# A change to a kernel

A Trainium2 kernel in Tile. Each change is traced through the code before it is run; then its result is given, and at the end why.

## The inputs

From the reference program:

~~~python
D_MODEL = 1024
BATCH = 1
SEQ = 1024
DEPTH = 1
GRID_W = 64
CTX_LEN = 256
ATT_HEADS = 16
ATT_KV_HEADS = 4
ATT_HEAD_DIM = 64
ATT_GROUP = ATT_HEADS // ATT_KV_HEADS
WINDOW = 128
ATT_BLOCK = 128
ROPE_BASE = 10000.0
ATT_SCALE = ATT_HEAD_DIM ** -0.5
ML_HEADS = 4
ML_QK_DIM = 128
ML_V_DIM = 256
ML_CHUNK = 128
D_FF = 2816
CONV_W = 3
EPS = 1e-6
NEG_INF = -1e30
ATT_Q_W = ATT_HEADS * ATT_HEAD_DIM
ATT_KV_W = ATT_KV_HEADS * ATT_HEAD_DIM
ML_QK_W = ML_HEADS * ML_QK_DIM
ML_V_W = ML_HEADS * ML_V_DIM
ML_GATE_W = 2 * 2 * ML_HEADS
IN_SPLITS = (ATT_Q_W, ATT_KV_W, ATT_KV_W, ML_QK_W, ML_QK_W, ML_V_W, ML_V_W, ML_GATE_W, D_MODEL, D_MODEL)
IN_W = ATT_Q_W + 2 * ATT_KV_W + 2 * ML_QK_W + 2 * ML_V_W + ML_GATE_W + 2 * D_MODEL
kernel_name = "hybrid_mlstm_swa_dit_layer"
_drawn_inputs = setup_inputs
def setup_inputs(seed: int = 0) -> dict:
    key = jax.random.key(seed)
    ks = jax.random.split(key, 24)
    f32 = jnp.float32
    def nrm(k, shape, scale):
        return jax.random.normal(k, shape, f32) * scale
    gate_offset = jnp.array([0.0, 3.0], f32).reshape(1, 1, 2, 1)
    return {
        "x": nrm(ks[0], (BATCH, SEQ, D_MODEL), 1.0),
        "c": nrm(ks[1], (BATCH, D_MODEL), 1.0),
        "ctx": nrm(ks[2], (BATCH, CTX_LEN, D_MODEL), 1.0),
        "c_ctx": nrm(ks[3], (D_MODEL,), 1.0),
        "w_mod": nrm(ks[4], (DEPTH, D_MODEL, 6 * D_MODEL), 0.5 * D_MODEL ** -0.5),
        "b_mod": nrm(ks[5], (DEPTH, 6 * D_MODEL), 0.02),
        "norm1_w": 1.0 + nrm(ks[6], (DEPTH, D_MODEL), 0.02),
        "w_in": nrm(ks[7], (DEPTH, D_MODEL, IN_W), D_MODEL ** -0.5),
        "q_norm_w": 1.0 + nrm(ks[8], (DEPTH, ATT_HEAD_DIM), 0.02),
        "k_norm_w": 1.0 + nrm(ks[9], (DEPTH, ATT_HEAD_DIM), 0.02),
        "attn_sink": nrm(ks[10], (DEPTH, ATT_HEADS), 0.5),
        "ml_gate_b": gate_offset + nrm(ks[11], (DEPTH, 2, 2, ML_HEADS), 0.3),
        "ml_norm_w": 1.0 + nrm(ks[12], (DEPTH, ML_V_W), 0.02),
        "w_branch_att": nrm(ks[13], (DEPTH, ATT_Q_W, D_MODEL), ATT_Q_W ** -0.5),
        "w_branch_ml": nrm(ks[14], (DEPTH, ML_V_W, D_MODEL), ML_V_W ** -0.5),
        "w_out": nrm(ks[15], (DEPTH, D_MODEL, D_MODEL), D_MODEL ** -0.5),
        "norm2_w": 1.0 + nrm(ks[16], (DEPTH, D_MODEL), 0.02),
        "w_up": nrm(ks[17], (DEPTH, D_MODEL, 2 * D_FF), D_MODEL ** -0.5),
        "conv_w": nrm(ks[18], (DEPTH, CONV_W, 2 * D_FF), CONV_W ** -0.5),
        "conv_b": nrm(ks[19], (DEPTH, 2 * D_FF), 0.02),
        "w_down": nrm(ks[20], (DEPTH, D_FF, D_MODEL), D_FF ** -0.5),
    }
def setup_inputs(seed=0):
    import zlib
    import numpy as np
    out = dict(_drawn_inputs(seed))
    spreads = {}
    factors = {'ctx': 4.151,
     'b_mod': 2.872,
     'norm1_w': 8.0,
     'q_norm_w': 8.0,
     'k_norm_w': 8.0,
     'attn_sink': 8.0,
     'ml_norm_w': 33.067,
     'norm2_w': 8.0,
     'conv_b': 8.0}
    for name, (base, spread) in spreads.items():
        noise = np.random.default_rng([zlib.crc32(name.encode()), seed]).standard_normal(out[name].shape)
        drawn = base * np.exp(spread * noise) if base else spread * noise
        out[name] = jnp.asarray(drawn.astype(out[name].dtype))
    for name, factor in factors.items():
        out[name] = (out[name] * factor).astype(out[name].dtype)
    return out
~~~

## The kernel

This version passes the check below. Parts that the changes do not touch are left out, as marked.

~~~python
import math
from contextlib import ExitStack
import concourse.bass as bass
import concourse.tile as tile
from concourse import mybir
from concourse._compat import with_exitstack
F32 = mybir.dt.float32
F32R = mybir.dt.float32r
AF = mybir.ActivationFunctionType
ALU = mybir.AluOpType
AX = mybir.AxisListType
PSUM = bass.MemoryType.PSUM
DRAM = bass.MemoryType.DRAM
P = 128
D = 1024
L = 1024
NCTX = 256
NT = NCTX + L
KT = D // P
NB = L // P
NCB = NCTX // P
# ... lines 22 to 30 left out
NFC = DFF // P
# ... lines 32 to 37 left out
def split_from(nc, hi, lo, src, eng="v"):
    copy_act(nc, hi, src)
    (nc.vector if eng == "v" else nc.gpsimd).tensor_tensor(lo, src, hi.bitcast(F32), op=ALU.subtract)
class Weights:
    def __init__(self, nc, tc, ctx, width, bufs, raw_bufs, name):
# ... lines 43 to 48 left out
        self.lp = ctx.enter_context(tc.tile_pool(name=f"{name}_l", bufs=bufs, reuse_waits="tile"))
    def pair(self, src, n, block=None):
        nc = self.nc
        self.n += 1
        i = self.n
        if block is None:
            raw = self.rp.tile([P, 2, self.W], F32, tag="raw", name=f"{self.name}r{i}")[:, :, :n]
        else:
            raw = block(f"{self.name}b{i}")[:, : 2 * n].rearrange("p (k c) -> p k c", k=2)
        nc.sync.dma_start(raw, src)
        h = self.hp.tile([P, 2, self.W], F32R, tag="h", name=f"{self.name}h{i}")[:, :, :n]
        lo = self.lp.tile([P, 2, self.W], F32R, tag="l", name=f"{self.name}l{i}")[:, :, :n]
        split_from(nc, h, lo, raw)
        return h, lo
    def load(self, src, n, block=None):
        out = []
        for k2 in range(KT // 2):
            h, lo = self.pair(src[:, 2 * k2 : 2 * k2 + 2, :], n, block)
            for j in range(2):
                out.append((h[:, j], lo[:, j]))
        return out
def mm3(nc, ps, lhs, rhs, ls, rs, start=True, stop=True):
# ... lines 71 to 80 left out
def layer_kernel(ctx: ExitStack, tc: tile.TileContext, A: dict, out: bass.AP, dbg=None):
    nc = tc.nc
    dbg = dbg or {}
    cp = ctx.enter_context(tc.tile_pool(name="cp", bufs=1, reuse_waits="tile"))
    dr = ctx.enter_context(tc.tile_pool(name="dr", bufs=1, space=DRAM, reuse_waits="tile"))
    ident = cp.tile([P, P], F32, name="ident")
    nc.sync.dma_start(ident, A["ident"])
# ... lines 88 to 95 left out
    mods = cp.tile([P, 4, KT], F32, name="mods")
    m2 = cp.tile([P, 3, KT], F32, name="m2")
    g_d = [dr.tile([1, D], F32, name=f"g{i}_d") for i in range(2)]
    sil = cp.tile([P, KT, 2], F32, name="sil")
    psx = ExitStack()
    ps1 = psx.enter_context(tc.tile_pool(name="ps_mm", bufs=2, space=PSUM, reuse_waits="tile"))
    pst = psx.enter_context(tc.tile_pool(name="ps_tp", bufs=3, space=PSUM, reuse_waits="tile"))
# ... lines 103 to 106 left out
    hH = [hp.tile([P, L], F32R, name=f"hH{k}") for k in range(KT)]
    hL = [hp.tile([P, L], F32R, name=f"hL{k}") for k in range(KT)]
    hT = list(zip(hH, hL))
    gtile = hp.tile([P, NBLK, 16], F32, name="gtile")
    gb = hp.tile([P, 16], F32, name="gb")
    def mm_tile(name):
        return ps1.tile([P, 512], F32, tag="mm", name=name)
    def fl_tile(name):
        return ps1.tile([P, 512], F32, tag="fl", name=name, bufs=1)
    def tp_tile(name):
        return pst.tile([P, 512], F32, tag="tp", name=name)
    def s_tile(name):
        return pss.tile([P, 1024], F32, tag="s", name=name)
    kx_d = dr.tile([NCB, P, MLH * DQK], F32, name="kx_d")
    vx_d = dr.tile([NCB, P, MLH * DV], F32, name="vx_d")
    E = Ctx()
    E.__dict__.update(
        nc=nc, tc=tc, A=A, ident=ident, expo=expo, vecT=vecT, mods=mods, m2=m2, g_d=g_d, wmod={}, hT=hT, gtile=gtile, gb=gb, dr=dr, out=out,
        attT_d=attT_d, mlT_d=mlT_d, sga_d=sga_d, sgm_d=sgm_d, kx_d=kx_d, vx_d=vx_d, sil3=sil, sil=sil[:, :, 0], dbg=dbg,
        mm_tile=mm_tile, fl_tile=fl_tile, tp_tile=tp_tile, s_tile=s_tile, psx_s=psx_s,
    )
    E.wts = Weights(nc, tc, ph1, 400, 5, 2, "w1")
    with ExitStack() as st:
        at = attention_setup(E, st)
        stage_startup(E, at)
        if "hT" in dbg:
            for k in range(KT):
                nc.sync.dma_start(dbg["hT"][0, k * P : (k + 1) * P], hH[k].bitcast(F32))
                nc.sync.dma_start(dbg["hT"][1, k * P : (k + 1) * P], hL[k].bitcast(F32))
        if dbg.get("stop") != "hT":
            stage_attention(E, st, at)
# ... lines 138 to 142 left out
    if dbg.get("stop") in ("hT", "att"):
# ... lines 144 to 157 left out
def dump(nc, tc, src, dst):
    with tc.tile_pool(name="dump", bufs=2, reuse_waits="tile") as dp:
# ... lines 160 to 163 left out
def mod_product(E, pool, n):
    nc, (i, k) = E.nc, divmod(n, KT)
    q, o = i // 2, i % 2 * 4
    if k == 0:
        E.macc = pool.tile([P, 512], F32, tag="macc", name=f"macc{i}", bufs=1)
    ws, bufs = E.wmod, 1 if q < 3 else 3
    for m in range(n, min(n + bufs, 48 if q < 3 else 64)):
        if m not in ws:
            ws[m] = pool.tile([P, 512], F32, tag="wmod", name=f"wmb{m}", bufs=bufs)
            nc.sync.dma_start(ws[m], E.A["w_modB"][m // KT][:, m % KT])
    w = ws.pop(n)
    if k == 0:
        nc.vector.tensor_scalar(E.macc, w, E.sil[:, 0:1], None, op0=ALU.mult)
    else:
        nc.vector.scalar_tensor_tensor(E.macc, w, E.sil[:, k : k + 1], E.macc, op0=ALU.mult, op1=ALU.add)
    if k < KT - 1:
        return
    ps = E.tp_tile(f"ms{i}")
    for j in range(4):
        nc.tensor.matmul(ps[:, j : j + 1], E.macc[:, j * P : (j + 1) * P], E.expo[:, 0:1], start=True, stop=True)
    b0 = 32 + (2 + q) * KT + o
    nc.vector.scalar_tensor_tensor(
        E.m2[:, q % 3, o : o + 4], ps[:, :4], -2.0, E.vecT[:, b0 : b0 + 4], op0=ALU.mult, op1=ALU.add
    )
    if i in (1, 7):
        pg = E.tp_tile(f"gT{q}")
        nc.tensor.transpose(pg[:KT, :P], E.m2[:, 0], E.ident)
        row = pool.tile([P, 512], F32, tag="wmod", name=f"grow{q}", bufs=bufs)[:KT, :P]
        nc.vector.tensor_copy(row, pg[:KT, :P])
        nc.sync.dma_start(E.g_d[q // 3].rearrange("o (k c) -> (o k) c", c=P), row)
def attention_setup(E, st):
    nc, tc, A = E.nc, E.tc, E.A
    ap = st.enter_context(tc.tile_pool(name="at1", bufs=1, reuse_waits="tile"))
    at = Ctx()
    maskA = ap.tile([P, 640], F32, name="maskA")
    mask7 = ap.tile([P, 512], F32, name="mask7")
    nsink = ap.tile([P, 16], F32, name="nsink")
    sink = ap.tile([P, 16], F32, name="sink")
    qw = ap.tile([P, 2, HD], F32, name="qw")
    TA = [ap.tile([P, NB, HD], F32, name=f"TA{i}") for i in range(2)]
    TB = [ap.tile([P, NB, HD], F32, name=f"TB{i}") for i in range(2)]
    def constants():
        nc.sync.dma_start(qw[:, 0], A["q_norm_w"].to_broadcast([P, HD]))
        nc.sync.dma_start(qw[:, 1], A["k_norm_w"].to_broadcast([P, HD]))
    def tables(cs):
        nc.sync.dma_start(cs, A["rope"].rearrange("(b p) c -> p b c", p=P))
        nc.sync.dma_start(sink, A["sink"].to_broadcast([P, 16]))
        nc.sync.dma_start(E.gb, A["gate_b"].to_broadcast([P, 16]))
        nc.sync.dma_start(maskA, A["maskA"])
        nc.sync.dma_start(mask7, A["mask7"])
        nc.gpsimd.tensor_scalar(nsink, sink, -1.0, 1.0, op0=ALU.mult, op1=ALU.mult)
        cosb, sinb = cs[:, :, 0:32], cs[:, :, 32:64]
        for i in range(2):
            w1 = qw[:, i, None, 0:32].to_broadcast([P, NB, 32])
            w2 = qw[:, i, None, 32:64].to_broadcast([P, NB, 32])
            nc.gpsimd.tensor_tensor(TA[i][:, :, 0:32], cosb, w1, op=ALU.mult)
            nc.gpsimd.tensor_tensor(TA[i][:, :, 32:64], cosb, w2, op=ALU.mult)
            nc.vector.scalar_tensor_tensor(TB[i][:, :, 0:32], sinb, -1.0, w2, op0=ALU.mult, op1=ALU.mult)
            nc.gpsimd.tensor_tensor(TB[i][:, :, 32:64], sinb, w1, op=ALU.mult)
    KcA = ap.tile([P, NKV, NCTX], F32R, name="KcA")
    KcB = ap.tile([P, NKV, NCTX], F32R, name="KcB")
    Vc = ap.tile([P, NCB, NKV, P], F32R, name="Vc")
    at.__dict__.update(maskA=maskA, mask7=mask7, nsink=nsink, sink=sink, qw=qw, TA=TA, TB=TB, KcA=KcA, KcB=KcB, Vc=Vc, constants=constants, tables=tables)
    return at
def stage_startup(E, at):
    nc, tc, A, ident, expo, vecT, mods = E.nc, E.tc, E.A, E.ident, E.expo, E.vecT, E.mods
    mm_tile, tp_tile, s_tile, wts = E.mm_tile, E.tp_tile, E.s_tile, E.wts
    H = KT // 2
    with ExitStack() as st:
        sp = st.enter_context(tc.tile_pool(name="st1", bufs=1, reuse_waits="tile"))
        wp = st.enter_context(tc.tile_pool(name="stw", bufs=2, reuse_waits="tile"))
        xp = st.enter_context(tc.tile_pool(name="stx", bufs=11, reuse_waits="tile"))
        def block(name):
            return xp.tile([P, D], F32, tag="x", name=name)
        rows = sp.tile([P, 2, P], F32, name="vrows")
        nc.sync.dma_start(rows, A["vecs"].rearrange("(a p) c -> p a c", p=P))
        pv = tp_tile("pv")
        for a in range(2):
            nc.tensor.transpose(pv[:, a * P : (a + 1) * P], rows[:, a], ident)
        nc.vector.tensor_copy(vecT, pv[:, :256])
        sil = E.sil3
        nc.scalar.activation(
            sil.rearrange("p k c -> p c k"), vecT[:, 0:16].rearrange("p (c k) -> p c k", c=2), AF.Silu
        )
        ss = sp.tile([P, NBLK], F32, name="ss")
        rs = sp.tile([P, NBLK], F32, name="rs")
        def load(i):
            t = block(f"x{i}")
            src = A["ctx"][i * P : (i + 1) * P] if i < NCB else A["x"][(i - NCB) * P : (i - NCB + 1) * P]
            nc.sync.dma_start(t, src)
            return t
        def norm(i, t):
            junk = wp.tile([P, D], F32, tag="junk", name=f"xj{i}", bufs=1)
            nc.scalar.activation(junk, t, AF.Square, accum_out=ss[:, i : i + 1])
# ... lines 258 to 273 stand in the diff
                nc.vector.tensor_tensor(mods[:, 2 + c, ks], pTv[:, 0, c], bT[:, 0, ks], op=ALU.add)
                nc.vector.scalar_tensor_tensor(mods[:, c, ks], pTv[:, 1, c], 1.0, bT[:, 1, ks], op0=ALU.add, op1=ALU.add)
                nc.vector.tensor_tensor(mods[:, c, ks], mods[:, c, ks], vecT[:, 16 + H * i : 16 + H * i + H], op=ALU.mult)
        def modulated(c, k, hi, lo, src, nm):
            w = hi.shape[1]
            f = sp.tile([P, 512], F32, tag="hf", name=f"hf{nm}", bufs=3)[:, :w]
            nc.scalar.activation(f, src, AF.Identity, bias=mods[:, 2 + c, k : k + 1], scale=mods[:, c, k : k + 1])
            split_from(nc, hi, lo, f)
        hc = [[sp.tile([P, NCTX], F32R, name=f"hc{x}{k}") for x in "HL"] for k in range(KT)]
        xc = []
        def turn_context(k2):
            pt = tp_tile(f"xct{k2}")
            for j in range(2):
                for c in range(NCB):
                    k = 2 * k2 + j
                    nc.tensor.transpose(
                        pt[:, (2 * j + c) * P : (2 * j + c + 1) * P], xc[c][:, k * P : (k + 1) * P], ident
                    )
            return pt
        def context(k2, pt):
# ... lines 294 to 321 stand in the diff
            kh = kk[:, : 2 * w].rearrange("p (h r d) -> p h r d", r=2, d=HD)
            kv = kf.rearrange("p (h d) -> p h d", d=HD)
            for r in range(2):
                copy_act(nc, kh[:, :, r].bitcast(F32R), kv)
            kl = wp.tile([P, 512], F32, tag="kl", name=f"kl{name}", bufs=1)
            kl4 = kl[:, : 2 * w].rearrange("p (h r d) -> p h r d", r=2, d=HD)
            for r in range(2):
                nc.vector.tensor_tensor(kl4[:, :, r].bitcast(F32R), kv, kh[:, :, r], op=ALU.subtract)
            return kk, kl
        def both(ps, w, n, ks):
            for k in ks:
                for c in range(NCB):
                    mm3(nc, ps[c][:, :n], hc[k : k + 2], w[k : k + 2], sl(c * P, P), sl(0, n), k == 0, k == KT - 2)
        X = {}
        def latent(t, k):
            pt = tp_tile(f"xt{t}_{k}")
            for c in range(4):
                nc.tensor.transpose(pt[:, c * P : (c + 1) * P], X[4 * t + c][:, k * P : (k + 1) * P], ident)
            hi, lo = E.hT[k]
            ts = sl(t * 512, 512)
            modulated(0, k, hi[:, ts], lo[:, ts], pt, f"{t}_{k}")
        pieces = [(t, k) for t in range(2) for k in range(KT)]
        def latents(n):
            for _ in range(min(n, len(pieces))):
                t, k = pieces.pop(0)
                if k == 0:
# ... lines 348 to 361 stand in the diff
            nc.vector.tensor_tensor(at.Vc[:, c, :, HD:P], pv, at.Vc[:, c, :, 0:HD].bitcast(F32), op=ALU.subtract)
        def context_keys():
            for c in range(NCB):
                ps = pkc[c]
                sq = wp.tile([P, 256], F32, tag="sq", name=f"sqc{c}", bufs=1)
                nc.scalar.activation(sq, ps[:, :256], AF.Square)
                rstd = wp.tile([P, 4], F32, tag="ssc", name=f"ssc{c}", bufs=2)
                nc.vector.tensor_reduce(rstd, sq.rearrange("p (h d) -> p h d", d=HD), axis=AX.X, op=ALU.add)
                nc.gpsimd.tensor_scalar(rstd, rstd, 1.0 / HD, EPS, op0=ALU.mult, op1=ALU.add)
                nc.gpsimd.tensor_tensor(rstd, rstd, expo[:, :4], op=ALU.pow)
                kf = wp.tile([P, 256], F32, tag="qf", name=f"kcf{c}", bufs=2)
                kv4 = kf.rearrange("p (h d) -> p h d", d=HD)
                nc.vector.tensor_tensor(
                    kv4, ps[:, :256].rearrange("p (h d) -> p h d", d=HD), rstd[:, :, None].to_broadcast([P, NKV, HD]), op=ALU.mult
                )
                nc.vector.tensor_tensor(kv4, kv4, at.qw[:, 1, None, :].to_broadcast([P, NKV, HD]), op=ALU.mult)
                kk, kl = k_stack(kf, NKV, f"c{c}")
                for src, dst in ((kk, at.KcA), (kl, at.KcB)):
                    pt = tp_tile(f"kct{c}")
                    for h in range(NKV):
                        nc.tensor.transpose(pt[:, h * P : (h + 1) * P], src[:, h * P : (h + 1) * P], ident)
                    copy_act(nc, dst[:, :, c * P : (c + 1) * P], pt.rearrange("p (h t) -> p h t", h=NKV))
        cs = sp.tile([P, NB, HD], F32, name="cs")
        for i in range(4):
            if i % 2:
                ps2 = s_tile(f"cx{i}")
                pcx = [ps2[:, c * 512 : (c + 1) * 512] for c in range(NCB)]
            else:
                pcx = [mm_tile(f"cx{i}_{c}") for c in range(NCB)]
            w = []
            for k in range(0, KT, 2):
                h, lo = wts.pair(A["w_cx"][i][:, k : k + 2, :], 388, block)
                w += [(h[:, j], lo[:, j]) for j in range(2)]
                both(pcx, w + [None] * (KT - len(w)), 388, (k,))
                latents(1)
                if i == 1 and k < 4:
                    for c in range(2 * k, 2 * k + 4, 2):
                        X[4 + c // 2] = load(NCB + 4 + c // 2)
            if i == 2:
                at.tables(cs)
            if i == 0:
                context_keys()
            for c in range(NCB):
                ps = pcx[c]
                kvx = wp.tile([P, 388], F32, tag="kvx", name=f"kvx{i}_{c}", bufs=3)
                a, z = i * 388, (i + 1) * 388
                mk, mv = min(max(512 - a, 0), 388), min(1536 - a, 388)
                if mk > 0:
                    copy_act(nc, kvx[:, :mk], ps[:, :mk], scale=DQK ** -0.5)
                    nc.sync.dma_start(E.kx_d[c][:, a : a + mk], kvx[:, :mk])
                if mk < mv:
                    nc.vector.tensor_copy(kvx[:, mk:mv], ps[:, mk:mv])
                    nc.sync.dma_start(E.vx_d[c][:, a + mk - 512 : a + mv - 512], kvx[:, mk:mv])
                if mv < 388:
                    nc.vector.tensor_tensor(E.gtile[:, c], ps[:, mv:388], E.gb, op=ALU.add)
def stage_attention(E, st, at):
    nc, tc, A, ident, expo, hT, wts, vecT = E.nc, E.tc, E.A, E.ident, E.expo, E.hT, E.wts, E.vecT
    mm_tile, tp_tile, s_tile, attT_d = E.mm_tile, E.tp_tile, E.s_tile, E.attT_d
    maskA, mask7, nsink, sink, TA, TB = at.maskA, at.mask7, at.nsink, at.sink, at.TA, at.TB
    KcA, KcB, Vc = at.KcA, at.KcB, at.Vc
    kp = st.enter_context(tc.tile_pool(name="atk", bufs=2, reuse_waits="tile"))
    wp = st.enter_context(tc.tile_pool(name="atw", bufs=2, reuse_waits="tile"))
    pp = st.enter_context(tc.tile_pool(name="atp", bufs=4, reuse_waits="tile"))
    fp = st.enter_context(tc.tile_pool(name="atf", bufs=2, reuse_waits="tile"))
    dp = st.enter_context(tc.tile_pool(name="atm", bufs=1, reuse_waits="tile"))
    G = {}
    S1, S2, S3, S4 = {}, {}, {}, {}
    def proj(g, b):
        if b == 0:
            G[g] = dict(
                w=wts.load(A["w_att0"] if g == 0 else A["w_att"][g - 1], 400 if g == 0 else 384),
                KA=kp.tile([P, L], F32R, tag="KA", name=f"KA{g}"),
                KB=kp.tile([P, L], F32R, tag="KB", name=f"KB{g}"),
                V=kp.tile([P, NB, P], F32R, tag="V", name=f"V{g}"),
            )
        n = f"{g}_{b}"
        ps = mm_tile(f"pq{n}")
        wn = 400 if g == 0 else 384
        mm3(nc, ps[:, :wn], hT, G[g]["w"], sl(b * P, P), sl(0, wn))
        if g == 0:
            nc.vector.tensor_tensor(E.gtile[:, NCB + b], ps[:, 384:400], E.gb, op=ALU.add)
# ... lines 443 to 454 left out
        for i, (o, nh) in enumerate(((0, 4), (256, 1))):
# ... lines 456 to 466 left out
    def stacks(g, b):
# ... lines 468 to 471 left out
        pt = tp_tile(f"qt{n}")
        for i in range(2):
            nc.tensor.transpose(pt[:, i * P : (i + 1) * P], qf[:, i * P : (i + 1) * P], ident)
        nc.tensor.transpose(pt[:, 256:384], kf.rearrange("p r d -> p (r d)"), ident)
        QT = wp.tile([P, 512], F32R, tag="QT", name=f"QT{n}", bufs=3)
        Q4 = QT.rearrange("p (i r t) -> p r i t", i=2, r=2)
        pq = pt[:, 0:256].rearrange("p (i t) -> p i t", i=2)
        halves = slice(0, HD), slice(HD, P)
        for r in range(2):
            hi, lo = halves[r], halves[1 - r]
            copy_act(nc, Q4[hi, r], pq[hi])
            nc.vector.tensor_tensor(Q4[lo, r], pq[hi], Q4[hi, r].bitcast(F32), op=ALU.subtract)
        ts = sl(b * P, P)
        copy_act(nc, G[g]["KA"][:, ts], pt[:, 256:384])
        nc.vector.tensor_tensor(G[g]["KB"][:, ts], pt[:, 256:384], G[g]["KA"][:, ts].bitcast(F32), op=ALU.subtract)
        S2[(g, b)] = (QT, ss)
    def scores(g, b):
# ... lines 489 to 492 left out
        W = nl + NCTX
# ... lines 494 to 498 left out
        for h in range(4):
            ps = s_tile(f"s{n}_{h}")
# ... lines 501 to 505 left out
            pm = pp.tile([P, 640], F32, tag="P", name=f"P{n}_{h}", bufs=8)
            hh = 4 * g + h
            nc.vector.tensor_tensor_reduce(
                pm[:, :W], ps[:, off : off + W], mask[:, :W], scale=ss[:, h : h + 1], scalar=nsink[:, hh : hh + 1],
                op0=ALU.add, op1=ALU.min, accum_out=st4[:, h : h + 1],
            )
            nc.scalar.activation(
                pm[:, :W], pm[:, :W], AF.Exp, bias=st4[:, h : h + 1], scale=-1.0, accum_out=st4[:, 4 + h : 5 + h]
            )
            Ps.append(pm)
# ... lines 516 to 522 left out
    def pv(g, b):
        n = f"{g}_{b}"
        Ps, b0, b1 = S3.pop((g, b))
        nk = b1 - b0 + NCB
        po = mm_tile(f"po{n}")
# ... lines 528 to 533 left out
        for kb in range(nk):
            pt = tp_tile(f"pt{n}_{kb}")
            for h in range(4):
                nc.tensor.transpose(pt[:, h * P : (h + 1) * P], Ps[h][:, kb * P : (kb + 1) * P], ident)
            ph = pp.tile([P, 512], F32R, tag="ph", name=f"ph{n}_{kb}", bufs=3)
            plo = pp.tile([P, 512], F32R, tag="pl", name=f"pl{n}_{kb}", bufs=3)
            split_from(nc, ph, plo, pt)
            parts.append((ph, plo))
# ... lines 542 to 553 left out
    def filler(n):
        c, t = n // 2, n % 2
        if t == 0:
            fh = fp.tile([P, KT, P], F32R, tag="fh", name=f"fh{c}")
            fl = fp.tile([P, KT, P], F32R, tag="fl", name=f"fl{c}")
            for i in range(2):
                raw = wts.rp.tile([P, 2, 400], F32, tag="raw", name=f"fr{c}_{i}").rearrange("p a b -> p (a b)")
                raw = raw[:, :512].rearrange("p (k c) -> p k c", c=P)
                nc.sync.dma_start(raw, A["w_g"][c][:, 4 * i : 4 * i + 4, :])
                split_from(nc, fh[:, 4 * i : 4 * i + 4], fl[:, 4 * i : 4 * i + 4], raw)
            FW[c] = [(fh[:, k], fl[:, k]) for k in range(KT)]
        ps = E.fl_tile(f"g{c}_{t}")
        mm3(nc, ps, FW[c], hT, sl(0, P), sl(t * 512, 512))
# ... lines 567 to 585 left out
def stage_mlstm(E, st):
    nc, tc, A, ident, expo, hT, wts, dr = E.nc, E.tc, E.A, E.ident, E.expo, E.hT, E.wts, E.dr
    mm_tile, tp_tile, s_tile, mlT_d, gtile = E.mm_tile, E.tp_tile, E.s_tile, E.mlT_d, E.gtile
# ... lines 589 to 606 left out
    H = {}
    def orders(h):
        f = list(range(NBLK))
        bk = [1, 0] + list(range(NBLK - 1, NCB - 1, -1))
        return [(0, f), (1, bk)] if h % 2 == 0 else [(1, bk), (0, f)]
    def v_tiles(h, j, src):
# ... lines 613 to 616 left out
        split_from(nc, vh[:, 0:DV], vl[:, 0:DV], src)
        return vh, vl
    def proj_kv(h):
        w = wts.load(A["w_ml"][h], 384)
        ks, vs = [None] * NBLK, [None] * NBLK
        for j in orders(h)[0][1]:
            k = kp.tile([P, DQK], F32, tag="k", name=f"k{h}_{j}")
            if j < NCB:
# ... lines 625 to 628 left out
            else:
                ps = mm_tile(f"kv{h}_{j}")
                mm3(nc, ps[:, :384], hT, w, sl((j - NCB) * P, P), sl(0, 384))
# ... lines 632 to 634 left out
        H[h] = dict(k=ks, V=vs)
    def proj_q(h):
        w = wts.load(A["w_mlqo"][h], 384)
        H[h]["wqo"] = w
        qT = []
        for t in range(2):
            ps = mm_tile(f"q{h}_{t}")
            mm3(nc, ps, w, hT, sl(0, DQK), sl(t * 512, 512))
            qh, ql = b512(f"qh{h}_{t}"), b512(f"ql{h}_{t}")
            split_from(nc, qh, ql, ps)
            qT.append((qh, ql))
        H[h]["qT"] = qT
    def trans_k(h):
        kT = []
        for t in range(2):
            pt = tp_tile(f"kT{h}_{t}")
            for c in range(4):
                nc.tensor.transpose(pt[:, c * P : (c + 1) * P], H[h]["k"][NCB + 4 * t + c], ident)
            kh, kl = b512(f"kh{h}_{t}"), b512(f"kl{h}_{t}")
            split_from(nc, kh, kl, pt)
            kT.append((kh, kl))
        H[h]["kT"] = kT
    def proj_o(h):
        w = H[h]["wqo"]
        sgs = [rp.tile([P, 4, DV], F32, tag="sg", name=f"sg{h}_{t}", bufs=2) for t in range(2)]
        for cc in range(NB) if h % 2 else range(NB - 1, -1, -1):
            ps = mm_tile(f"mo{h}_{cc}")
            mm3(nc, ps[:, :DV], hT, w, sl(cc * P, P), sl(DQK, DV))
            fn = AF.Sigmoid if h == MLH - 1 else AF.Copy
            nc.scalar.activation(sgs[cc // 4][:, cc % 4], ps[:, :DV], fn)
        H[h]["sg"] = sgs
    GC = {}
    def gate_math():
        with ExitStack() as s2:
            gp = s2.enter_context(tc.tile_pool(name="gt", bufs=1, reuse_waits="tile"))
# ... lines 670 to 691 left out
            def place(dst, src_of):
# ... lines 693 to 696 left out
                nc.vector.tensor_copy(b3[:, :, 1::-1], src_of(1, 0, NCB))
                nc.vector.tensor_copy(b3[:, :, NBLK - 1 : NCB - 1 : -1], src_of(1, NCB, NBLK))
# ... lines 699 to 701 left out
            def to_rows(src, name):
                pt = tp_tile(f"gT{name}")
                nc.tensor.transpose(pt[:, :P], src, ident)
                o = t128(name)
                nc.vector.tensor_copy(o[0:64], pt[0:64, :P])
                nc.vector.tensor_copy(o[64:128], pt[64:128, P - 1 :: -1] if False else pt[64:128, 0:P][:, ::-1])
# ... lines 708 to 714 left out
            pr = tp_tile("grow")
            nc.tensor.transpose(pr[0:1, 0:P], b[:, P - 1 : P], ident)
            nc.tensor.transpose(pr[0:1, P : 2 * P], ml[:, P - 1 : P], ident)
            row = gp.tile([1, 3 * P], F32, name="grow_s")
            nc.vector.tensor_copy(row[:, 0 : 2 * P], pr[0:1, 0 : 2 * P])
            mrow = gp.tile([1, P], F32, name="gmrow")
            nc.vector.memset(mrow, 0.0)
            sc = gp.tile([1, 16], F32, name="gsc")
            for d in range(2):
                for h in range(4):
# ... lines 725 to 729 left out
                    nc.vector.tensor_copy(mrow[:, o + 1 : o + NBLK], sc[:, 0 : NBLK - 1])
            pc = tp_tile("gcol")
            nc.tensor.matmul(pc[:, 0:1], mrow, ones[0:1, 0:1], start=True, stop=True)
# ... lines 733 to 745 left out
            nc.vector.tensor_scalar(dg, ident, wI[:, P - 1 : P], None, op0=ALU.mult)
            pd = tp_tile("gdec")
# ... lines 748 to 759 left out
            pcs = tp_tile("gcols")
            for i, (nm, src) in enumerate((("g", g), ("wI", wI), ("wK", wK), ("em", em))):
                nc.tensor.transpose(pcs[:, i * P : (i + 1) * P], nat(src, f"gn{nm}"), ident)
                cols[nm] = i * P
            call = mp.tile([P, 512], F32, name="gcall")
            nc.vector.tensor_copy(call, pcs)
            GC.update(u_d=u_d, dec=dec, col=lambda nm, r: call[:, cols[nm] + r : cols[nm] + r + 1])
    def rowidx(d, h, c):
        if d == 0:
            j = c
        else:
            j = (NCB - 1 - c) if c < NCB else NCB + (NBLK - 1 - c)
        return d * 64 + h * NBLK + j
    def core(h):
        hd = H[h]
# ... lines 775 to 778 left out
        for t in range(2):
            pS = mm_tile(f"S{h}_{t}")
            for c in range(4):
                mm3(nc, pS[:, c * P : (c + 1) * P], [kT[t]], [qT[t]], sl(c * P, P), sl(c * P, P))
            for d in range(2):
                u = wp.tile([P, 4, P], F32, tag="ub", name=f"ub{h}_{t}_{d}", bufs=2)
                tt = t if d == 0 else 1 - t
                r0 = d * 64 + h * NBLK + NCB + 4 * tt
# ... lines 787 to 792 left out
                for c in range(4):
                    r = rowidx(d, h, NCB + 4 * t + c)
# ... lines 795 to 798 left out
                split_from(nc, sh, slo, Dm)
# ... lines 800 to 803 left out
        def update(d, i, c):
            r = rowidx(d, h, c)
            nm = f"{h}_{d}_{i}"
            kh = wp.tile([P, DQK], F32R, tag="kwh", name=f"kwh{nm}", bufs=3)
            kl = wp.tile([P, DQK], F32R, tag="kwl", name=f"kwl{nm}", bufs=3)
# ... lines 809 to 811 left out
            pd = psd.tile([P, 512], F32, tag="d", name=f"dC{nm}")
            mm3(nc, pd[:, :DVA], [(kh, kl)], [VA[c]], sl(0, P), sl(0, DVA))
            if i == 0:
                Cs[d] = wp.tile([P, DVA], F32, tag=f"C{d}", name=f"C{nm}", bufs=1)
# ... lines 816 to 820 left out
            if i >= NCB - 1:
                ch = wp.tile([P, DVA], F32R, tag=f"CH{d}", name=f"CH{nm}", bufs=3)
                cl = wp.tile([P, DVA], F32R, tag=f"CL{d}", name=f"CL{nm}", bufs=3)
                split_from(nc, ch, cl, Cs[d])
                CHL[d][i + 1] = (ch, cl)
        def output(d, i, c, first):
            r = rowidx(d, h, c)
            nm = f"{h}_{d}_{i}"
            cc = c - NCB
            t, o = cc // 4, (cc % 4) * P
            ps = tp_tile(f"o{nm}")
            mm3(nc, ps[:, :DVA], [SD[d][t]], [VA[c]], sl(o, P), sl(0, DVA))
            pi = tp_tile(f"i{nm}")
            mm3(nc, pi[:, :DVA], [qT[t]], [CHL[d].pop(i)], sl(o, P), sl(0, DVA))
            num = wp.tile([P, 260], F32, tag="num", name=f"nm{nm}", bufs=3)
# ... lines 836 to 848 left out
        for i in range(NBLK):
# ... lines 850 to 852 left out
            if i >= NCB:
# ... lines 854 to 859 left out
    def readout(h):
        hf, sgs = H[h]["hf"], H[h]["sg"]
# ... lines 862 to 873 left out
    def turn(h):
        hf = H[h]["hf"]
        for t in halves(h):
            for v in range(2):
                pt = tp_tile(f"mt{h}_{t}_{v}")
                for c in range(4):
                    nc.tensor.transpose(pt[:, c * P : (c + 1) * P], hf[:, 4 * t + c, v * P : (v + 1) * P], ident)
                o = rp.tile([P, 512], F32, tag="mo", name=f"mo{h}_{t}_{v}", bufs=2)
                nc.scalar.activation(o, pt, AF.Copy, scale=mlw[:, 2 * h + v : 2 * h + v + 1])
# ... lines 883 to 900 left out
def stage_tail(E, st):
    nc, tc, A, ident, expo, vecT, dr, out, dbg = E.nc, E.tc, E.A, E.ident, E.expo, E.vecT, E.dr, E.out, E.dbg
    attT_d, mlT_d, sga_d, sgm_d = E.attT_d, E.mlT_d, E.sga_d, E.sgm_d
    mm_tile, tp_tile, s_tile = E.mm_tile, E.tp_tile, E.s_tile
# ... lines 905 to 910 left out
    xts.append(left("xt6", 8))
# ... lines 912 to 916 left out
    def load_w(src, nm, gate=None):
        out = []
        for k4 in range(2):
            raw = rawp.tile([P, 4, 512], F32, tag="raw", name=f"{nm}r{k4}")
            for k2 in range(2):
                E.lastw = nc.sync.dma_start(raw[:, 2 * k2 : 2 * k2 + 2], src[:, 4 * k4 + 2 * k2 : 4 * k4 + 2 * k2 + 2, :])
            for k2 in range(2):
                if gate is not None:
                    two = raw[:, 2 * k2 : 2 * k2 + 2]
                    nc.vector.tensor_tensor(two, two, gate[:, None, :].to_broadcast([P, 2, 512]), op=ALU.mult)
                h, lo = op4(f"{nm}h{k4}_{k2}"), op4(f"{nm}l{k4}_{k2}")
                split_from(nc, h, lo, raw[:, 2 * k2 : 2 * k2 + 2].rearrange("p k c -> p (k c)"))
                for j in range(2):
                    out.append((h[:, j * 512 : (j + 1) * 512], lo[:, j * 512 : (j + 1) * 512]))
# ... lines 931 to 934 left out
    gp = sM.enter_context(tc.tile_pool(name="tlg", bufs=1, reuse_waits="tile"))
# ... lines 936 to 941 left out
    def load_T(src, nm, pools, ts=(0, 1), r=None):
        r = r or [[], []]
        for t in ts:
            for k in range(KT):
                if nm == "aT" and t == 0 and k >= 4:
                    if k % 2 == 0:
                        two = op4(f"{nm}r{k}_{t}", F32)
                    raw = two[:, k % 2 * 512 : k % 2 * 512 + 512]
                else:
                    raw = op2(f"{nm}r{k}_{t}", F32)
                E.last = nc.sync.dma_start(raw, src[k * P : (k + 1) * P, t * 512 : (t + 1) * 512])
                hl = [x512(f"{nm}{x}{k}_{t}", pool=pools[t][k // 4]) for x in "hl"]
                split_from(nc, hl[0], hl[1], raw)
                r[t].append(hl)
# ... lines 956 to 959 left out
    tiles = [(n, t, c) for n in range(2) for t in range(2) for c in range(4)]
# ... lines 961 to 964 left out
    def ahead(pool, src, tag, nm, bufs):
        got, todo = {}, list(range(16))
        def take(i):
            while todo and todo[0] <= i + 3:
                j = todo.pop(0)
                got[j] = pool.tile([P, 512], F32, tag=tag, name=f"{nm}{j}", bufs=bufs)
# ... lines 971 to 980 left out
    def ml_load(q):
        if q in range(16):
            raws[q] = op2(f"mTr{q}", F32)
            nc.sync.dma_start(raws[q], mlT_d[q % KT * P : (q % KT + 1) * P, q // KT * 512 : (q // KT + 1) * 512])
    def ml_split(q):
        if q in raws:
            hl = [x512(f"mT{x}{q}", pool=3 + q // 4) for x in "hl"]
            split_from(nc, *hl, raws[q])
            mT[q // KT].append(hl)
    for i, (n, t, c) in enumerate(tiles):
# ... lines 991 to 994 left out
        ps = mm_tile(f"ya{i}")
# ... lines 996 to 1003 left out
        if i == 11:
            with tc.issue_after(sto.ins):
                wm = load_w(A["w_bm"][0], "wbm0")
    def norm_factors():
        nc.vector.scalar_tensor_tensor(m2[:, 1], m2[:, 1], 1.0, vecT[:, V_N2 : V_N2 + KT], op0=ALU.add, op1=ALU.mult)
        nc.vector.tensor_scalar(m2[:, 1], m2[:, 1], float(D) ** 0.5, None, op0=ALU.mult)
    w = wm
# ... lines 1011 to 1014 left out
    yT = [[None] * KT, [None] * KT]
    gate, first = ahead(gp, sgm_d, "sg", "sgm", 6), ahead(mp, y1_d, "y1", "y1", 4)
    for i, (n, t, c) in enumerate(tiles):
# ... lines 1018 to 1020 left out
        ps = mm_tile(f"ym{i}")
# ... lines 1022 to 1026 left out
        split_from(nc, yh, yl, sg)
# ... lines 1028 to 1037 left out
    def project(n, b, w):
        ps = mm_tile(f"op{n}_{b}")
        mm3(nc, ps, yT[b // 4], w, sl((b % 4) * P, P), sl(0, 512))
        half = acc[b][:, n * 512 : (n + 1) * 512]
        nc.vector.tensor_tensor(half, ps, half, op=ALU.add)
# ... lines 1043 to 1053 left out
    H = KT // 2
    B = {}
    homes = dict(b11=5, b21=6, t2=4, t1=0, b22=1, t3=2, t4=3)
    def put(m, k, src, s=slice(0, 512)):
        if B.setdefault(m, [None] * H)[k] is None:
            B[m][k] = [x512(f"{m}{x}{k}", pool=homes[m]) for x in "hl"]
        split_from(nc, *[o[:, s] for o in B[m][k]], src)
    def affine(f, pt, k):
        nc.scalar.activation(f, pt, AF.Identity, bias=m2[:, 0, k : k + 1], scale=m2[:, 1, k : k + 1])
    def raw0(k):
        return acc[k // 2][:, (k % 2) * 512 : (k % 2 + 1) * 512]
    def first_half(k0):
        for k in range(k0, k0 + H):
            pt = tp_tile(f"x2t{k}")
            for c in range(4):
                nc.tensor.transpose(pt[:, c * P : (c + 1) * P], xs[c][k // 4][:, (k % 4) * P : (k % 4 + 1) * P], ident)
            affine(raw0(k), pt, k)
            put("b11" if k < H else "b21", k % H, raw0(k))
    RAW, t2r = [[], []], g1b.rearrange("p (k t) -> p k t", k=H)
    cols = slice(0, 256), slice(256, 512)
    sub = lambda o, a, b: nc.vector.tensor_tensor(o, a, b, op=ALU.subtract)
    def pair_sums(g, k, f):
        pt = tp_tile(f"x2p{g}_{k}")
        for i in range(2):
            for c in range(2):
                o = (2 * i + c) * P
                nc.tensor.transpose(pt[:, o : o + P], acc[4 + 2 * g + c][:, (k + i * H) * P : (k + i * H + 1) * P], ident)
        for i in range(2):
            affine(f[:, cols[i]], pt[:, cols[i]], k + i * H)
        RAW[g].append(f)
# ... lines 1084 to 1087 left out
        b21 = raw0(k + H)[:, cols[g]]
# ... lines 1089 to 1092 left out
    def put_t1(g):
        for k in range(H):
            put("t1", k, raw0(k)[:, cols[g]], cols[g])
    psc = E.psx_s
    U = Units(
        nc, lambda j: A["w_up"][j], lambda n: rawp.tile([P, KT, 256], F32, tag="raw", name=n), op4, op2,
        lambda tag, n: dict(A=mm_tile, B=tp_tile, C=lambda n: E.c_tile(n))[tag](n),
# ... lines 1100 to 1109 left out
    E.c_tile = lambda n: psc.tile([P, 512], F32, tag="C", name=n)
# ... lines 1111 to 1125 left out
    first_half(H)
    project(1, 6, w)
    square(6)
    fa = [op2(f"fa{k}", F32) for k in range(H)]
    for k in range(H):
# ... lines 1131 to 1135 left out
    for k in range(H):
# ... lines 1137 to 1141 left out
    for k in range(H):
# ... lines 1143 to 1147 left out
    for k in range(H):
# ... lines 1149 to 1153 left out
    for k in range(H):
        for g in range(2):
            put("b22", k, RAW[g][k][:, cols[1]], cols[g])
    for k in range(H):
        put("t4", k, raw0(k + H))
    E.__dict__.update(xm_d=xm_d, g2b=g2b, sA=sA, sX=sX, x512=x512, rawp=rawp, op4=op4, op2=op2, accp=accp, U=U)
    stage_ffn(E, st)
def product(nc, ps, lhs, rhs, start, stop=True):
# ... lines 1162 to 1164 left out
        nc.tensor.matmul(ps, lh, rh, start=start and i == 0, stop=False, skip_group_check=True)
        nc.tensor.matmul(ps, lh, rl, start=False, stop=False, skip_group_check=True)
        nc.tensor.matmul(ps, ll, rh, start=False, stop=stop and i == n - 1, skip_group_check=True)
class Units:
    def __init__(self, nc, src, raw, op4, op2, bank, out, B):
        self.nc, self.src, self.raw, self.op4, self.op2, self.bank, self.out, self.B = nc, src, raw, op4, op2, bank, out, B
# ... lines 1171 to 1175 left out
    def op(pair, o):
        return [(pair[0][:, o + k], pair[1][:, o + k]) for k in range(4)]
    def pair(self, j, nm, new, src):
        p = self.v(new(f"{nm}h{j}")), self.v(new(f"{nm}l{j}"))
        split_from(self.nc, *p, src)
        return p
    def lead(self, j):
        self.raws[j] = raw = self.raw(f"ur{j}")
        self.nc.sync.dma_start(raw, self.src(j))
        self.R1[j] = self.pair(j, "r1", self.op4, raw[:, :, 0:P])
# ... lines 1186 to 1201 left out
    def prep(self, j):
        raw, t = self.raws[j], self.nc.vector.tensor_tensor
# ... lines 1204 to 1208 left out
        self.Q[j] = [self.pair(j, "q1", self.op4, s12)]
    def prep2(self, j):
        raw, t = self.raws.pop(j), self.nc.vector.tensor_tensor
# ... lines 1212 to 1215 left out
        self.Q[j] += [self.pair(j, "q2", self.op4, s34), self.pair(j, "r2", self.op2, a22)]
# ... lines 1217 to 1238 left out
def stage_ffn(E, st):
    nc, tc, A, vecT, dr, out = E.nc, E.tc, E.A, E.vecT, E.dr, E.out
# ... lines 1241 to 1243 left out
    NK, H = NFC // 2, slice(0, 512)
# ... lines 1245 to 1248 left out
    def conv_gate(j, ua, ug):
        res = []
        for u, ch in ((ua, j), (ug, NFC + j)):
# ... lines 1252 to 1257 left out
            res.append(r)
# ... lines 1259 to 1265 left out
    def weight_sums(k):
# ... lines 1267 to 1273 left out
        for i, o in enumerate((wa[:, t0], wb[:, t1], wa[:, t1], wb[:, t0])):
# ... lines 1275 to 1301 left out
    def operands(i):
        p, k0, n = pieces[i]
        if i % 7 < 2:
            raw = rawp.tile([P, 2, D], F32, tag="raw", name=f"dr{i}")
# ... lines 1306 to 1308 left out
        raw = [r.rearrange("p (k c) -> p k c", k=2) for r in raw]
        out = []
        for r, src in zip(raw, PRODS[p]):
            nc.sync.dma_start(r[:, :n], src(k0, n))
        for k in range(n):
            pairs = []
            for r, x in zip(raw, "fw"):
                pr = [E.x512(f"d{x}{y}{i}_{k}", pool=homes[i % len(homes)]) for y in "hl"]
                split_from(nc, *pr, r[:, k])
                pairs.append(pr)
            out.append(pairs)
# ... lines 1320 to 1343 left out
    def finish(q, ps, add):
# ... lines 1345 to 1347 left out
        for c in range(4):
            x = dx.tile([P, 512], F32, tag="xm", name=f"xm{q}{c}")
            nc.sync.dma_start(x, xm_d[(4 * r + c) * P : (4 * r + c + 1) * P, ns])
            xm.append(x)
# ... lines 1352 to 1360 left out
    def ahead(q, add):
        r, ns = q[0], (t0, t1)[q[1]]
        xm = []
        for c in range(4):
# ... lines 1365 to 1368 left out
            xm.append(x)
        return xm
    TAIL = 3
    xb = lambda p: [f(f"dx{p}_{c}") for c, f in enumerate((E.fl_tile, E.c_tile, E.c_tile, E.tp_tile))]
    yb = lambda p: [f(f"dy{p}_{c}") for c, f in enumerate((E.tp_tile, E.tp_tile, E.mm_tile, E.mm_tile))]
# ... lines 1374 to 1376 left out
        ps = banks[p] = banks[p - 2] if p in (2, 5, 6) else (yb if p % 2 else xb)(p)
# ... lines 1378 to 1414 left out
def host_arrays(inp):
# ... lines 1416 to 1422 left out
    a["ident"] = np.eye(P, dtype=np.float32)
# ... lines 1424 to 1429 left out
    wm = f["w_mod"][0]
    a["w_modA"] = np.stack([pk(np.concatenate([wm[:, i * 512 : i * 512 + 512], wm[:, 1024 + i * 512 : 1536 + i * 512]], axis=1)) for i in range(2)])
    a["w_modB"] = np.stack([pk(wm[:, 2048 + q * 512 : 2560 + q * 512]) for q in range(8)])
# ... lines 1433 to 1436 left out
    a["w_kc"], a["w_vc"] = pk(ak), pk(av)
# ... lines 1438 to 1473 left out
def kernel(**inputs):
# ... lines 1475 to 1479 left out
    A = {
# ... lines 1481 to 1488 left out
~~~

## The check

Each version is built for the chip and then run in the instruction-level simulator with its race detector on. The run must end, and the outputs must be finite and agree with the reference within bounds. A version can fail by a data race, a semaphore race, a deadlock, NaN or inf, wrong values, a read of memory that it has not written, or a refusal by the build. The simulator fills memory that was never written with NaN and refuses most reads of bytes that still belong to an earlier tile. Tile gives a tile its slot at its first write; tiles of one tag take their slots in the order in which the code first writes them, while other ready work may be reordered; a deadlock over slots is found when the kernel is built.

## Change 1, to the kernel above

~~~diff
--- before.py
+++ after.py
@@ -258,16 +258,20 @@
             nc.gpsimd.tensor_scalar(ss[:, i : i + 1], ss[:, i : i + 1], 1.0 / D, EPS, op0=ALU.mult, op1=ALU.add)
             nc.gpsimd.tensor_tensor(rs[:, i : i + 1], ss[:, i : i + 1], expo[:, 0:1], op=ALU.pow)
             nc.vector.tensor_scalar(t, t, rs[:, i : i + 1], None, op0=ALU.mult)
+        silp = sp.tile([P, KT, 4], F32R, name="silp")
+        split_from(nc, silp[:, :, 0:2], silp[:, :, 2:4], sil)
+        fold = sp.tile([4, 2], F32, name="fold")
+        nc.vector.tensor_tensor(fold, ident[:4, 0:2], ident[:4, 2:4], op=ALU.add)
         pm0 = s_tile("pm0")
-        pm = [[pm0[:2, 0:512], pm0[:2, 512:1024]], [mm_tile("pm2")[:2], mm_tile("pm3")[:2]]]
+        pm = [[pm0[:4, 0:512], pm0[:4, 512:1024]], [mm_tile("pm2")[:4], mm_tile("pm3")[:4]]]
         bT = vecT[:, 32:48].rearrange("p (s k) -> p s k", s=2)
         def modulation(i):
-            mrow = sp.tile([P, 1024], F32, name=f"mrow{i}", tag="mrow")[:2]
+            mrow = sp.tile([P, 1024], F32, name=f"mrow{i}", tag="mrow")[:4]
             nc.vector.tensor_copy(mrow[:, 0:512], pm[i][0])
             copy_act(nc, mrow[:, 512:1024], pm[i][1])
             pT = tp_tile(f"pmT{i}")
             for j in range(8):
-                nc.tensor.transpose(pT[:, 2 * j : 2 * j + 2], mrow[:, j * P : (j + 1) * P], ident[:2, :2])
+                nc.tensor.matmul(pT[:, 2 * j : 2 * j + 2], mrow[:, j * P : (j + 1) * P], fold, start=True, stop=True)
             pTv = pT[:, :16].rearrange("p (s k c) -> p s c k", s=2, c=2)
             ks = slice(H * i, H * i + H)
             for c in (1, 0):
@@ -294,28 +298,6 @@
             for j in range(2):
                 k = 2 * k2 + j
                 modulated(1, k, *hc[k], pt[:, j * NCTX : (j + 1) * NCTX], f"c{k}")
-        for i in range(2):
-            for k in range(KT):
-                w = block(f"wm{i}_{k}")
-                nc.sync.dma_start(w, A["w_modA"][i][:, k])
-                for n in range(2):
-                    nc.tensor.matmul(
-                        pm[i][n], sil[:, k], w[:, n * 512 : (n + 1) * 512], start=k == 0, stop=k == KT - 1
-                    )
-                if i == 0 and k in (3, 4):
-                    xc.append(load(k - 3))
-            if i == 0:
-                modulation(0)
-                for c in range(NCB):
-                    norm(c, xc[c])
-                for k2 in range(2):
-                    context(k2, turn_context(k2))
-        at.constants()
-        wkc = wts.load(A["w_kc"], 256, block)
-        pts = [turn_context(k2) for k2 in (2, 3)]
-        modulation(1)
-        for k2 in (2, 3):
-            context(k2, pts[k2 - 2])
         def k_stack(kf, nh, name):
             w = nh * HD
             kk = wp.tile([P, 512], F32, tag="kk", name=f"kk{name}", bufs=1)
@@ -348,14 +330,48 @@
                     for c in range(4):
                         norm(NCB + 4 * t + c, X[4 * t + c])
                 latent(t, k)
+        def weights(i, k):
+            w = block(f"wm{i}_{k}")
+            nc.sync.dma_start(w, A["w_modA"][i][:, k])
+            s = k if i == 0 else H + k % H
+            hi, lo = E.hT[s]
+            split_from(nc, hi, lo, w)
+            for n in range(2):
+                for j, part in enumerate((hi, lo)):
+                    nc.tensor.matmul(
+                        pm[i][n], silp[:, k], part[:, n * 512 : (n + 1) * 512],
+                        start=k + j == 0, stop=k + j == KT,
+                    )
+        def part(src, k, nm):
+            h, lo = wts.pair(src[:, k : k + 2, :], 256, block)
+            return [None] * k + [(h[:, j], lo[:, j]) for j in range(2)]
+        for k in range(KT):
+            weights(0, k)
+            if k in (3, 4):
+                xc.append(load(k - 3))
+        modulation(0)
+        for c in range(NCB):
+            norm(c, xc[c])
+        for k2 in range(2):
+            context(k2, turn_context(k2))
+        ps2 = s_tile("pkc")
+        pkc = [ps2[:, c * 512 : (c + 1) * 512] for c in range(NCB)]
+        pvc = [E.fl_tile("pvc0"), tp_tile("pvc1")]
+        for ps, src, nm in ((pkc, A["w_kc"], "k"), (pvc, A["w_vc"], "v")):
+            for k in range(0, H, 2):
+                both(ps, part(src, k, nm), 256, (k,))
+        for k in range(KT):
+            weights(1, k)
+        at.constants()
+        pt = turn_context(2)
+        modulation(1)
+        context(2, pt)
+        context(3, turn_context(3))
         for c in range(4):
             X[c] = load(NCB + c)
-        pkc = [mm_tile(f"pkc{c}") for c in range(NCB)]
-        both(pkc, wkc, 256, range(0, KT, 2))
-        wvc = wts.load(A["w_vc"], 256, block)
-        ps2 = s_tile("pvc")
-        pvc = [ps2[:, c * 512 : (c + 1) * 512] for c in range(NCB)]
-        both(pvc, wvc, 256, range(0, KT, 2))
+        for ps, src, nm in ((pkc, A["w_kc"], "k"), (pvc, A["w_vc"], "v")):
+            for k in range(H, KT, 2):
+                both(ps, part(src, k, nm), 256, (k,))
         for c in range(NCB):
             pv = pvc[c][:, :256].rearrange("p (h d) -> p h d", d=HD)
             copy_act(nc, at.Vc[:, c, :, 0:HD], pv)
~~~

### Trace

1. The hunks, in order.
 - Hunk 1a: adds `silp` [128,8,4] F32R and `fold` [4,2] F32 to pool `sp`, and a `split_from` of `sil` into `silp`.
 - Hunk 1b: the `pm` views go from 2 to 4 partitions (one `s` tile, two `mm` tiles). `mrow` becomes `[:4]`. Eight transposes into `pT` become eight matmuls with `fold`.
 - Hunk 2: removes the old modulation loop, `at.constants()`, `wkc`, and `pts`.
 - Hunk 3a: adds `weights(i, k)`, which stages each `w_modA` block as a hi/lo pair in `E.hT[s]`, and `part`, which builds one weight pair.
 - Hunk 3b: new order. `pkc` moves from `mm` to `s`, `pvc` moves from `s` to one `fl` and one `tp` tile, and both are accumulated in two halves around `weights(1, k)`.

2. Operands of `silp`. `sil` here is `E.sil3`, shape [128,8,2]. `silp[:, :, 0:2]` and `silp[:, :, 2:4]` have the same shape. `split_from` writes the high part on the scalar engine, then `src - hi.bitcast(F32)` on the vector engine. Both SBUF inputs start at partition 0, so the quadrant hazard of the Trainium skill's VectorE page does not arise. `sil` is written by the Silu activation printed earlier in the function. All four columns of every k are therefore written before `silp[:, k]` is read.

3. Does `fold` undo the split? `ident[:4, 0:2]` has rows (1,0),(0,1),(0,0),(0,0). `ident[:4, 2:4]` has rows (0,0),(0,0),(1,0),(0,1). The sum has a 1 where r%2 == c.
 Rows 0 and 1 of `pm` are high(sil) for the two conditions, and rows 2 and 3 are low(sil). A matmul computes lhsT.T @ rhs, so `pT[p, 2j+c]` = mrow[c, jP+p] + mrow[c+2, jP+p]. That is the column layout `pTv` decodes with (s k c), as before. The contraction is over 4 partitions, both operands start at 0, and the output is [128,2] F32 in PSUM.
 Each `start=True` clears bits of the bank but not data, as the Trainium skill's PSUM page says. Each matmul owns its two columns and nothing accumulates, so columns 0 to 15 all hold values. The sum is right.

4. The flags of `weights`. First trip k=0, j=0: `start=k + j == 0` is true. At k=0, j=1 the sum is 1, false. At k=3 the sums are 3 and 4, neither flag. At k=7, j=0 the sum is 7; at j=1 it is 8 == KT, so stop is set.
 No other (k, j) gives 8. `pm[i][n]` is a whole bank for each n (two halves of the 4 KiB `s` tile, or two `mm` tiles), so the interleaved n groups do not clear each other's bits.
 The value is (hi+lo of sil) times (hi+lo of w), all four cross terms, so precision is kept.

5. Are the operands legal? `silp[:, k]` is F32R [128,4] with contiguous columns and the moving side is F32R [128,512]; 512 fp32 outputs are one bank. Both operands are F32R, written through the same `split_from` that feeds `mm3`. Does a float32r matmul with only 4 stationary columns meet a rule? The Trainium skill's PSUM page says float32r forces the column group mask, yet clearing follows the quadrants written; that is quadrant 0 of a bank this group owns alone. It states no minimum column count. A small uncertainty stays.

6. Staging in `hT`. With i=0, s = k, 0 to 7. With i=1, s = 4 + k%4: k=0 gives 4, k=3 gives 7, k=4 gives 4 again, k=7 gives 7. `hi` and `lo` are [128,1024], as is `w`.
 Does `weights(1, 0)` overwrite `hT[4]` while `weights(0, 4)` still reads it? These are ordinary tile accesses, so Tile orders the write after the matmuls. The first real contents come from `latent(t, k)`, called only in `latents` in the cx loop and emitted after every `weights` call. Each t writes its own 512 columns; both halves are rewritten for all eight k.

7. `s` and `mm` slots. `pm0` is first written at `weights(0, 0)` and last read in `modulation(0)`. `s_tile("pkc")` follows, so its wait is met by instructions that need nothing of `pkc`.
 `pkc` is last read in `context_keys()`, called at i == 0, before `s_tile("cx1")` at i == 1. `pm2` and `pm3` are last read in `modulation(1)`, before `cx0_0` and `cx0_1` take `mm`. In the earlier version `cx0` had to wait for a reader emitted later; that is gone.

8. `tp` slots, three. The order of first writes is pv, pmT0, xct0, xct1, pvc1, xct2, pmT1, xct3, then xt tiles. `pvc1` stays until the `Vc` copies, leaving two.
 Could xct2 and pmT1 block each other? xct2 takes one slot and waits for mods 4 to 7. pmT1 takes the other and needs only `pm[1]` and `fold`. After `modulation(1)` its slot frees, `context(2, pt)` frees xct2, and xct3 gets a slot. The second half then finishes `pvc1`. No cycle. `fl` has one slot, first taken here by `pvc0` and released before the filler uses it.

9. The halved accumulation. `part(src, 2, nm)` returns two Nones and two pairs, so `w[2:4]` picks the pairs; at k=6 there are six Nones and `w[6:8]` is right. `both` passes start at k == 0 and stop at k == 6.
 First half k=0,2 reads `hc[0..3]`, written by `context(0)` and `context(1)` from mods 0 to 3, set by `modulation(0)`. Second half k=4,6 reads `hc[4..7]`, written after `modulation(1)`.
 Do the `weights(1, k)` matmuls between the halves disturb the open groups? They write the two `mm` banks. The open banks are the two of `s`, one `fl` and one `tp`, so bits set at k=0 survive until k=4.

10. `x` ring (11) and weight rings (5). Each `wm` block frees after its split, and each `part` block likewise. The long-lived ones are two `xc` tiles, freed by `turn_context(3)`, and four `X` tiles. That is 6 of 11, with X[4..7] loaded at i == 1 as before, when `xc` is gone. Each h/l pair frees after its own matmuls, fewer held than the four pairs of `wkc`.

11. Names and moved reads. `pkc` and `pvc` are bound before `context_keys()` runs. `part` inside `weights` is a local loop name and does not shadow the outer function for its callers. `at.constants()` still precedes the reads of `at.qw` in `context_keys` and `tables`. The SBUF growth is 128 + 8 bytes before padding; the total cannot be formed.

12. No fault was found. The riskiest new access is the reuse of `E.hT[s]` as staging while matmuls read it and latents later own it; it closes because Tile tracks those accesses and `modulated(0, k, hi[:, ts], lo[:, ts], pt, ...)` rewrites every column. What is left is an unseen limit on a 4-column float32r operand, or space. The forecast is a pass.

Verdict before the run: it passes the check (chance of passing: 86 in 100).

### Result

The version passed the check.

## Why change 1 passed

A near version deadlocked:

~~~text
DeadlockException: Deadlock detected!
Tile pmT1_448 (needed by I-449, InstMatmult from kernel.py::274) is waiting for a slot of tag 'tp' of pool 'ps_tp' (bufs=3); all of that tag's slots are held by pvc1_296, xct2_435, xct3_440.
Tile w1h12_669 (needed by I-671, InstActivation from kernel.py::37) is waiting for a slot of tag 'h' of pool 'w1_h' (bufs=5); all of that tag's slots are held by w1h11_642, w1h5_489, w1h6_507, w1h7_525, w1h8_543.
Tile w1b15_817 (needed by I-818, InstDMACopy from kernel.py::58) is waiting for a slot of tag 'x' of pool 'stx' (bufs=11); all of that tag's slots are held by w1b12_667, w1b13_755, w1b14_786, x2_479, x3_481, x4_483, x5_485, x6_782, x7_784, x8_813, x9_815.
[cut]
~~~

From that version to this one:

~~~diff
--- before.py
+++ after.py
@@ -364,8 +364,8 @@
             weights(1, k)
         at.constants()
-        pts = [turn_context(k2) for k2 in (2, 3)]
+        pt = turn_context(2)
         modulation(1)
-        for k2 in (2, 3):
-            context(k2, pts[k2 - 2])
+        context(2, pt)
+        context(3, turn_context(3))
         for c in range(4):
             X[c] = load(NCB + c)
~~~

The tightest place is tag `tp`, with `bufs=3`. The change moves one value accumulator there: `pvc = [E.fl_tile("pvc0"), tp_tile("pvc1")]`. `pvc1` is written in the first half of the sum and is read only after the second half, which needs `hc[4]` to `hc[7]`. Two slots remain.

The line that keeps it right is `pt = turn_context(2)`, followed by `modulation(1)`. `xct2` takes one slot and `pmT1` the other. `pmT1` needs only `pm[1]` and `fold`, so `mods` gets written, `context(2, pt)` frees `xct2`, and `context(3, turn_context(3))` finds a slot.

The near version wrote `pts = [turn_context(k2) for k2 in (2, 3)]` before `modulation(1)`. Its message lists exactly `pvc1_296, xct2_435, xct3_440` as holders while `pmT1_448` waits. Both `xct` tiles wait for `mods` that only `pmT1` can supply, and `pvc1` waits for the `hc` made from them. The waits on tags `h` and `x` are likely downstream.

The kernel before the change also turned both blocks first, but its `pvc` lay in an `s` tile, so `pmT1` had the third slot. The deciding rule, that a tile waits until its tag has a free slot, comes from the message.

On a chip. No chip run of this version is shown, and a pass in the simulator leaves that open.

The trace in hindsight. Step 8 decided it: it lists the first writes in order, sees that `pvc1` leaves two slots, and shows that `pmT1` needs nothing held by `xct2`. That is the cycle the near version closed.

Step 10 is false in "That is 6 of 11". `X[0..3]` are read until `latent(0, 7)` at the end of i == 1, while `X[4..7]` are loaded at k = 0 and 2 of that trip, so the peak is 8 long-lived tiles. The near message shows x2 to x9 held. Three slots remain for weight blocks, enough here.

The pass settles for the checker step 5's doubt over the 4-column float32r operand and step 11's unformed space total. Step 12 ranks the `hT` staging as riskiest; the evidence points to `tp`.

To carry over. When an accumulator that stays open across a stage moves into a small rotating PSUM tag, count the slots left and check that each tile whose release depends on a later tile of that tag still leaves a slot for it.
